# A change to a kernel

A Trainium2 kernel in raw Bass. Each change is traced through the code before it is run; then its result is given, and at the end why.

## The inputs

From the reference program:

~~~python
D_MODEL = 2048
BATCH = 1
SEQ = 256
DEPTH = 1
DEC_BATCH = 8
DEC_SEQ = 4
PAST_LEN = 1024
PAGE_SIZE = 128
MIX_W = D_MODEL
ATT_W = MIX_W // 2
POOL_W = MIX_W - ATT_W
ATT_HEAD_DIM = 128
ATT_HEADS = ATT_W // ATT_HEAD_DIM
POOL_WINDOWS = (2, 4, 8, 16)
POOL_GROUP_W = POOL_W // len(POOL_WINDOWS)
POOL_HIST = max(POOL_WINDOWS) - 1
IN_W = 3 * ATT_W + ATT_HEADS + POOL_W
Q_BLOCK = 128
PEER_HEADS = 8
PEER_NKEYS = 128
PEER_EXPERTS = PEER_NKEYS * PEER_NKEYS
PEER_TOPK = 16
PEER_QDIM = 256
PEER_HALF = PEER_QDIM // 2
PEER_BLOCK = 128
NORM_EPS = 1e-6
NEG_INF = -1e30
kernel_name = 'fox_pool_peer_hybrid_step'
~~~

The reference program's inputs, by name, type and shape:

~~~text
x_prompt: float32 [1, 256, 2048]
x_sample: float32 [8, 4, 2048]
c_prompt: float32 [1, 2048]
c_sample: float32 [8, 2048]
cache_k: float32 [1, 80, 128, 8, 128]
cache_v: float32 [1, 80, 128, 8, 128]
cache_logf: float32 [1, 80, 128, 8]
state_pool: float32 [1, 8, 15, 1024]
page_table: int32 [8, 8]
w_ada: float32 [1, 2048, 12288]
b_ada: float32 [1, 12288]
g_pre_mix: float32 [1, 2048]
g_post_mix: float32 [1, 2048]
g_pre_ffn: float32 [1, 2048]
g_post_ffn: float32 [1, 2048]
w_in: float32 [1, 2048, 4104]
b_f: float32 [1, 8]
w_pool: float32 [1, 4, 256, 256]
pool_scale: float32 [1, 1024]
w_out: float32 [1, 2048, 2048]
w_peer_q: float32 [1, 2048, 2048]
peer_subkeys: float32 [1, 8, 2, 128, 128]
peer_u: float32 [1, 16384, 2048]
peer_v: float32 [1, 16384, 2048]
~~~

## The kernel

This version passes the check below. Parts that the changes do not touch are left out, as marked.

~~~python
import numpy as np
import concourse.bass as bass
from concourse import mybir
F32 = mybir.dt.float32
U32 = mybir.dt.uint32
I32 = mybir.dt.int32
ALU = mybir.AluOpType
ACT = mybir.ActivationFunctionType
AX_X = mybir.AxisListType.X
P = 128
D = 2048
KC = D // P
NP_TOK, NB, NQ = 256, 8, 4
NS_TOK = NB * NQ
NT = NP_TOK + NS_TOK
ND = NT - P
NROW = 1 + NB
HEADS, HD = 8, 128
PAGES = 8
POOL_PAGES = 80
HIST = 15
WINDOWS = (2, 4, 8, 16)
SK = 128
TOPK = 16
SLOTS = 8
EPS = 1e-6
NEG = -1e30
LOWEST = -3.0e38
C_ID, C_ONE, C_NTRI, C_NONE, C_MASK, C_SUF = 0, 128, 256, 384, 512, 768
C_NT32, C_MNEW, C_IOTA, C_RC, C_PART, C_FOLD, C_END = 896, 928, 992, 1120, 1184, 1185, 1313
R_C, R_BADA, R_G, R_PS, R_BF, R_WF, R_END = 0, 144, 240, 304, 312, 320, 448
PHASES = [("ada01", 4, "AAAAAAAA"), ("p", 2, "WAWAWAWA"), ("q", 2, "WAWAWAWA"), ("kv0", 4, "WKKWKKAA"),
          ("kv1", 4, "WKKWKKAA"), ("v", 4, "VVVVVVVV"), ("out", 4, "OAOAOAOA"), ("ada5", 2, "AAAAAAAA"),
          ("peer", 68, "DDDDGGGG")]
DENSE = 4
Q_TILES, KEYS = KC, SK
class Phase:
    def __init__(self, rounds, kinds, used0, loads, gathers):
        self.rounds, self.kinds, self.used0 = rounds, kinds, used0
        self.gathers = [k in "KVG" for k in kinds]
        self.inc = [32 if k in "KV" else 16 for k in kinds]
        self.base = [(gathers if g else loads)[r] for r, g in enumerate(self.gathers)]
def ring_plan():
    plan, used, loads, gathers = {}, 1, [0] * SLOTS, [0] * SLOTS
    for name, rounds, kinds in PHASES:
        ph = plan[name] = Phase(rounds, kinds, used, loads, gathers)
        for r in range(SLOTS):
            (gathers if ph.gathers[r] else loads)[r] += rounds * ph.inc[r]
        used += rounds
    return plan
PLAN = ring_plan()
class Order:
    def __init__(self, eng, sem):
        self.eng, self.sem, self.base, self.k = eng, sem, 0, 0
    def __call__(self, ins):
        self.k += 1
        ins.then_inc(self.sem, 1)
        self.eng.wait_ge(self.sem, self.base + self.k)
    def enter(self, i, per, first=0):
        self.start, self.per = self.base + self.k - first * per, per
        self.base, self.k = self.start + i * per, 0
    def leave(self, count):
        assert self.k == self.per, (self.k, self.per)
        self.base, self.k = self.start + count * self.per, 0
def build(nc, x_t, cst_in, prm_in, w_ada, w_in, w_out, w_pq, cache_k, cache_v, cache_f, pages_bc, pages_col,
# ... lines 66 to 69 left out
    hT = sb("hT", [P, KC, NT], F32)
    big = sb("big", [P, 48 * NT + 6656 + 3 * HEADS * HD], F32)
# ... lines 72 to 75 left out
    cst = sb("cst", [P, C_END], F32)
# ... lines 77 to 86 left out
    PS = nc.alloc_psum_tensor("PS", [P, 8, 512], F32)
    psum_flat = PS[:, :, :].rearrange("p a b -> p (a b)")
    ident, ones = cst[:, C_ID:C_ID + P], cst[:, C_ONE:C_ONE + P]
# ... lines 90 to 103 left out
    NA = 8 * (HIST + NP_TOK)
    NX = NA + 8 * NB * (HIST + NQ)
    def ext(prompt, sample):
        return (prompt.rearrange("p (c t) -> p c t", c=8), sample.rearrange("p (c b t) -> p c b t", c=8, b=NB))
# ... lines 108 to 118 left out
    PT = [work[:, 5432 + 384 * n:5432 + 384 * (n + 1)] for n in range(2)]
# ... lines 120 to 122 left out
    PnT = work[0:32, 6264:6520].rearrange("p (g m) -> p g m", g=2)
    lfrows = work[0:NS_TOK, 6520:6648]
    PTs = hF[:, 0:2048].rearrange("p (g n m) -> p g n m", g=2, n=PAGES)
    Og = work[:, 0:2048].rearrange("p (g n) -> p g n", g=2)
    W = big[:, 0:KEYS * ND].rearrange("p (n t) -> p n t", t=ND)
    skT = big[:, 9728:11776].rearrange("p (k n) -> p k n", k=KC)
    q2T = big[:, 11776:16384].rearrange("p (k t) -> p k t", k=KC)
    scr = big[:, 16384:18432]
    small = big[:, 18432:20480]
    FREE_Q, FREE_SCR = 9728 // ND, 16384 // ND
    h2n = vF[:, 0:D]
    act, gate0, gate2s = (vF[:, 2048 + n * P:2176 + n * P] for n in range(3))
    lists = vF[:, 2432:2432 + 3 * ND].rearrange("p (c t) -> p c t", c=3)
    e1d, e2d, gate1, e1s, e2s = (cst[:, C_NTRI + n * P:C_NTRI + (n + 1) * P] for n in range(5))
    v16 = small[:, 0:256].rearrange("p (k n) -> p k n", n=TOPK)
    i16 = small[:, 256:512].bitcast(U32).rearrange("p (k n) -> p k n", n=TOPK)
    i16f = small[:, 512:768].rearrange("p (k n) -> p k n", n=TOPK)
    top = small[:, 768:896].rearrange("p (h n) -> p h n", n=TOPK)
    sel, sela, selb = (small[:, 896 + n * P:1024 + n * P].bitcast(U32).rearrange("p (h n) -> p h n", n=TOPK)
                       for n in range(3))
    saf, sbf, e1t, e2t = (small[:, 1280 + n * P:1408 + n * P] for n in range(4))
    eidx = small[:, 1792:1920]
    gsum = mxs[:, 0:8]
    grec = mxs[:, 8:16]
    fss = mxs[:, 16:19]
    iota = cst[:, C_IOTA:C_IOTA + P]
    hits2 = [hT[:, 4 * n:4 * n + 4, 0:P] for n in range(2)]
    hits1 = [hT[:, 8 + 2 * n:10 + 2 * n, 0:P].rearrange("p a (c i) -> p a c i", c=2) for n in range(2)]
    spreads = [hT[:, n, P:2 * P] for n in range(3)]
    fT = hT
    def sem(name):
        return nc.alloc_semaphore(name)
    landed = [sem(f"landed{n}") for n in range(SLOTS)]
    gathered = [sem(f"gathered{n}") for n in range(SLOTS)]
    used = [sem(f"used{n}") for n in range(SLOTS)]
    emptied = [sem(f"emptied{n}") for n in range(7)]
    (x_in, cst_ready, prm_ready, pages_in, hist_ready, wpool_ready, sk_ready, out_done) = map(sem, (
        "x_in", "cst_ready", "prm_ready", "pages_in", "hist_ready", "wpool_ready", "sk_ready", "out_done"))
    dve_own = sem("dve_own")
    sq_ready, ssq_done, var_ready, std_ready = map(sem, ("sq_ready", "ssq_done", "var_ready", "std_ready"))
    sqsum_ready, h2mul_ready = sem("sqsum_ready"), sem("h2mul_ready")
    biasT_done, bias_kept, k_kept = sem("biasT_done"), sem("bias_kept"), sem("k_kept")
    ada_summed, cstage_ready = sem("ada_summed"), sem("cstage_ready")
    silu_ready, adanat_kept, adaT_done, ada_kept = map(sem, ("silu_ready", "adanat_kept", "adaT_done", "ada_kept"))
    pgidx_ready, lfg_in, lfpT_done, lfp_kept, suf_done, suf_kept = map(sem, (
        "pgidx_ready", "lfg_in", "lfpT_done", "lfp_kept", "suf_done", "suf_kept"))
    h_ready, lf_done, lfabs_ready, lfexp_ready, lfu_ready, lfln_ready, lf_ready = map(sem, (
        "h_ready", "lf_done", "lfabs_ready", "lfexp_ready", "lfu_ready", "lfln_ready", "lf_ready"))
    kv_sent, pool_sent, pstage_ready = sem("kv_sent"), sem("pool_sent"), sem("pstage_ready")
    qz_ready, new_done, newmax_ready, negmax_ready, exp_ready = map(sem, (
        "qz_ready", "new_done", "newmax_ready", "negmax_ready", "exp_ready"))
    vnT_done, vn_kept, pooled_ready, pmap_done = map(sem, ("vnT_done", "vn_kept", "pooled_ready", "pmap_done"))
    sample_done = sem("sample_done")
    vn1_kept, a1_ready, hact_ready, zT_done, z_kept = map(sem, ("vn1_kept", "a1_ready", "hact_ready", "zT_done", "z_kept"))
    s_done, smax_ready, p_exp, p_ready, pT_done, pT_kept, att_done, att_kept = map(sem, (
        "s_done", "smax_ready", "p_exp", "p_ready", "pT_done", "pT_kept", "att_done", "att_kept"))
    psT_done, psT_kept, den_ready, og_kept, oT_done, oT_kept = map(sem, (
        "psT_done", "psT_kept", "den_ready", "og_kept", "oT_done", "oT_kept"))
    x1_ready, h2_ready, h2T_done, h2n_kept = map(sem, ("x1_ready", "h2_ready", "h2T_done", "h2n_kept"))
    sc_done, sc_read, gsub_ready, gexp_ready = map(sem, ("sc_done", "sc_read", "gsub_ready", "gexp_ready"))
    uidx_ready, act_ready, gelu_ready, f_ready, fT_done, fT_kept, y_ready = map(sem, (
        "uidx_ready", "act_ready", "gelu_ready", "f_ready", "fT_done", "fT_kept", "y_ready"))
    gates_ready, lists_done, lists_kept, hits_ready, gw_done, w_ready = map(sem, (
        "gates_ready", "lists_done", "lists_kept", "hits_ready", "gw_done", "w_ready"))
    sums_ready, folded, fvar_ready, froot_ready, spread_ready, fcopy_ready, quarter_ready = map(sem, (
        "sums_ready", "folded", "fvar_ready", "froot_ready", "spread_ready", "fcopy_ready", "quarter_ready"))
    UNITS = 2 * HEADS
    OUT_FILLS = (15, 15, 6, 4)
    PEER = PLAN["peer"]
    GROUPS = ND // 4
    SCORES_AT, LISTS_AT, EXP_AT, HITS_AT = (12, 40), 82, (60, 80), (88, 4)
    def dense_slot(n):
        return n % DENSE, n // DENSE
    def gather_slot(n):
        return DENSE + n % (SLOTS - DENSE), n // (SLOTS - DENSE)
    U0, V0 = Q_TILES, Q_TILES + KEYS
    FILLS_U = (23, 23, 14)
    TILE_ROWS = (P, P, NS_TOK)
    TILE_COLS = [(0, P), (P, 2 * P), (2 * P, NT)]
    def arrived(eng, ph, r, i):
        eng.wait_ge((gathered if ph.gathers[r] else landed)[r], i * ph.inc[r] + (ph.base[r] + ph.inc[r]))
    block = nc.Block()
    blk = block.__enter__()
    @blk.sync
    def _(sp):
        for r in range(SLOTS):
            sp.sem_inc(used[r], 1)
        sp.dma_start(prm[:, :], prm_in).then_inc(prm_ready, 16)
        sp.dma_start(cst[:, :], cst_in).then_inc(cst_ready, 16)
        def stream(phase, tile_of, start=0, end=None):
            ph = PLAN[phase]
            with sp.Fori(start, end or ph.rounds) as i:
                for r in range(SLOTS):
                    if not ph.gathers[r]:
                        kind = ph.kinds[r]
                        sp.wait_ge(used[r], i + ph.used0)
                        sp.dma_start(ring[:, r, :], tile_of(kind, ph.kinds[:r].count(kind), i)).then_inc(landed[r], 16)
# ... lines 220 to 234 left out
        for b in range(2):
            sp.wait_ge(emptied[b], 1 + OUT_FILLS[b])
        sp.wait_ge(used[1], PLAN["v"].used0 + 4)
        sp.dma_start(kv_out, uT[:, 8:24, :]).then_inc(kv_sent, 16)
# ... lines 239 to 242 left out
        def stream_dense(table, first, count):
            with sp.Fori(0, count // DENSE) as i:
                for r in range(DENSE):
                    sp.wait_ge(used[r], i + (PEER.used0 + first // DENSE))
                    sp.dma_start(ring[:, r, :], table[i * DENSE + r]).then_inc(landed[r], 16)
# ... lines 248 to 286 left out
        def gather_rows(table, first, n0, n1):
            for n in range(n0, n1):
                r, i = gather_slot(first + n)
                pool.wait_ge(used[r], PEER.used0 + i)
                pool.indirect_dma_start(
                    out=ring[:, r, :], out_offset=None, in_=table,
                    in_offset=bass.IndirectOffsetOnAxis(ap=uidx[:, n:n + 1], axis=0)).then_inc(gathered[r], 16)
# ... lines 294 to 298 left out
    def _(a):
        fn = nc.scalar.activation
# ... lines 301 to 304 left out
        a.wait_ge(x_in, 16)
        fn(hT[:, :, :], xT[:, :, :], ACT.Square).then_inc(sq_ready, 1)
        def root(n, c0=0, c1=NT):
            a.wait_ge(var_ready, n + 1)
            fn(rstd[:, c0:c1], rstd[:, c0:c1], ACT.Sqrt).then_inc(std_ready, 1)
        def keep_adanat(count, bank=7):
            a.wait_ge(ada_summed, count)
            fn(ada_nat[:, :], PS[:, bank, :], ACT.Copy).then_inc(adanat_kept, 1)
        keep_adanat(1)
        root(0)
# ... lines 315 to 319 left out
        a.wait_ge(zT_done, 1)
        fn(rstd[0:HEADS, :], PS[0:HEADS, 6, 0:NT], ACT.Copy).then_inc(z_kept, 1)
        a.wait_ge(lfabs_ready, 1)
        fn(lfs[:, 1], lfs[:, 1], ACT.Exp).then_inc(lfexp_ready, 1)
        a.wait_ge(lfu_ready, 1)
        fn(lfs[:, 3], lfs[:, 2], ACT.Ln).then_inc(lfln_ready, 1)
        def evacuate(phase, kind, chunk0, banks, one):
            ph = PLAN[phase]
            slots = [r for r in range(SLOTS) if ph.kinds[r] == kind]
            with a.Fori(0, ph.rounds) as i:
                for n, r in enumerate(slots):
                    a.wait_ge(used[r], i + (ph.used0 + 1))
                    bank = n % banks
                    one(i * len(slots) + (chunk0 + n), bank).then_inc(emptied[bank], 1)
        def keep_u(n, bank):
            return fn(uT[:, bass.ds(n, 1), :], PS[:, bank:bank + 1, 0:NT], ACT.Copy)
        def sampled_exp(g):
            a.wait_ge(negmax_ready, g + 1)
            fn(Pnat[:, g, :], Pnat[:, g, :], ACT.Exp, bias=mxs[:, 64 + g:65 + g],
               accum_out=mxs[:, 66 + g:67 + g]).then_inc(exp_ready, 1)
            fn(Snew[:, g, :], Snew[:, g, :], ACT.Exp, bias=mxs[:, 64 + g:65 + g],
               accum_out=mxs[:, 68 + g:69 + g]).then_inc(exp_ready, 1)
        def keep_psT(g):
            a.wait_ge(psT_done, g + 1)
            fn(PTs[:, g].rearrange("p (a b) m -> p a (b m)", a=2), PS[:, 2:4, :], ACT.Copy)
            fn(PnT[:, g, :], PS[0:32, 6, P * g:P * (g + 1)], ACT.Copy).then_inc(psT_kept, 1)
        evacuate("p", "W", 24, 4, keep_u)
        evacuate("q", "W", 0, 4, keep_u)
        keep_adanat(3)
        evacuate("kv0", "W", 8, 2, keep_u)
        for n in range(8):
            a.wait_ge(pmap_done, n + 1)
            fn(mixT[:, 8 + n, :], PS[:, n % 3, 0:NT], ACT.Copy,
               scale=prm[:, R_PS + n:R_PS + n + 1]).then_inc(emptied[n % 3], 1)
        sampled_exp(0)
        a.wait_ge(pool_sent, 16)
# ... lines 356 to 359 left out
        a.wait_ge(vnT_done, 2)
        fn(vnat[:, 1, :].rearrange("p (a b) -> p a b", a=2), PS[:, 4:6, :], ACT.Copy).then_inc(vn1_kept, 1)
        def keep_og(g):
            a.wait_ge(used[7], PLAN["v"].used0 + 2 * (g + 1))
            fn(Og[:, g, :].rearrange("p (a b) -> p a b", a=2), PS[:, 6:8, :], ACT.Copy,
               scale=mxs[:, 72 + g:73 + g]).then_inc(og_kept, 1)
        def keep_pT(h):
            a.wait_ge(pT_done, 2 * h + 2)
            if h >= 2:
                a.wait_ge(att_done, h - 1)
            fn(PT[h % 2], PS[:, 2 + h % 2, 0:384], ACT.Copy).then_inc(pT_kept, 1)
        def keep_att(h):
            a.wait_ge(att_done, h + 1)
            fn(mixT[:, h, 0:NP_TOK], PS[:, 4 + h % 2, 0:NP_TOK], ACT.Copy).then_inc(att_kept, 1)
        for u in range(UNITS + 5):
            if u < UNITS:
# ... lines 376 to 392 left out
        def keep_m(n, bank):
            keep_u(n, bank)
            return fn(uT[:, bass.ds(n + KC, 1), :], PS[:, bank:bank + 1, 0:NT], ACT.Square)
# ... lines 396 to 398 left out
        for g in range(4):
            a.wait_ge(x1_ready, g + 1)
            fn(hT[:, 4 * g:4 * g + 4, :], xT[:, 4 * g:4 * g + 4, :], ACT.Square).then_inc(sq_ready, 1)
        root(2)
        for g in range(4):
# ... lines 404 to 407 left out
        def keep_q(n, bank):
            return fn(q2T[:, n, :], PS[:, bank, 0:NT], ACT.Copy)
        for n in range(Q_TILES):
            r, i = dense_slot(n)
            bank = 5 + n % 2 if n < 4 else (n - 4) % 3
            a.wait_ge(used[r], PEER.used0 + i + 1)
            keep_q(n, bank).then_inc(emptied[bank], 1)
            if n == 1:
                a.wait_ge(h2T_done, 1)
                fn(h2n.rearrange("p (a b) -> p a b", a=4), PS[:, 0:4, :], ACT.Copy).then_inc(h2n_kept, 1)
            if n == 3:
                keep_adanat(6)
        def exp_gates(t):
            a.wait_ge(gsub_ready, t + 1)
            g = (gate0, gate1, gate2s)[t][0:TILE_ROWS[t], :]
            fn(g, g, ACT.Exp).then_inc(gexp_ready, 1)
        for n in range(KEYS):
            r, i = dense_slot(U0 + n)
            if n == EXP_AT[0]:
                exp_gates(0)
                exp_gates(1)
            if n == EXP_AT[1]:
                exp_gates(2)
            if n == FREE_Q:
                a.wait_ge(sc_done, 6)
            if n == FREE_SCR:
                a.wait_ge(lists_kept, 1)
            a.wait_ge(used[r], PEER.used0 + i + 1)
            fn(W[:, n, :], PS[:, n % 3, 0:ND], ACT.Gelu).then_inc(emptied[n % 3], 1)
        a.wait_ge(act_ready, 1)
        fn(act, act, ACT.Gelu).then_inc(gelu_ready, 1)
        r, i = dense_slot(V0 + KEYS - 1)
        a.wait_ge(used[r], PEER.used0 + i + 1)
        fn(ring[:, 0, :], psum_flat[:, 0:D], ACT.Square, accum_out=fss[:, 1:2]).then_inc(sums_ready, 1)
        fn(ring[:, 1, 0:512], PS[:, 4, :], ACT.Square, accum_out=fss[:, 2:3]).then_inc(sums_ready, 1)
        a.wait_ge(f_ready, 1)
        fn(ring[:, 2, :], h2n, ACT.Square, accum_out=fss[:, 0:1]).then_inc(sums_ready, 1)
        a.wait_ge(fvar_ready, 1)
        fn(fss, fss, ACT.Sqrt).then_inc(froot_ready, 1)
        a.wait_ge(sample_done, 1)
        fn(fT[:, :, NP_TOK:NT].rearrange("p (j c) m -> p j c m", c=4),
           PS[:, 6, :].rearrange("p (c j m) -> p j c m", c=4, j=4), ACT.Copy).then_inc(fT_kept, 1)
    @blk.tensor
    def _(pe):
        mm = nc.tensor.matmul
        fills = [0] * 7
        def ada_edge(opening, bank=7):
            for j in range(4):
                last = mm(PS[32 * j:32 * j + NROW, bank, :], mask2[:, 0:NROW], cst[:, 0:512],
                          start=opening, stop=not opening, skip_group_check=True)
            if not opening:
                last.then_inc(ada_summed, 1)
        def ada_tile(ph, r, i, c_rows, bank=7):
            arrived(pe, ph, r, i)
            for j in range(4):
                last = mm(PS[32 * j:32 * j + NROW, bank, :], c_rows, ring[:, r, 512 * j:512 * (j + 1)],
                          start=False, stop=False, skip_group_check=True)
            last.then_inc(used[r], 1)
        def turn_ada(count, bank=7):
            pe.wait_ge(adanat_kept, count)
            for c in range(4):
                last = nc.tensor.transpose(PS[:, bank, P * c:P * c + P], ada_nat[:, P * c:P * c + P], ident)
            last.then_inc(adaT_done, 1)
        def log_forget_turn():
            pe.wait_ge(lfg_in, 16)
            for h in range(HEADS):
                last = nc.tensor.transpose(PS[:, 5, 64 * h:64 * h + 64], lfg[:, P * h:P * h + P], ident[0:64, 0:64])
            last.then_inc(lfpT_done, 1)
        def log_forget_sums():
            pe.wait_ge(lfp_kept, 1)
            mm(PS[:, 5, :], suffix, lfp, start=True, stop=False)
            mm(PS[:, 5, :], ones, lfsuf, start=False, stop=True).then_inc(suf_done, 1)
        def log_forget_rows():
            pe.wait_ge(suf_kept, 1)
            for g in range(2):
                for n in range(PAGES):
                    last = nc.tensor.transpose(PS[:, (0, 2)[g] + n // 4, P * (n % 4):P * (n % 4) + P],
                                               bias[:, g, n, :], ident)
            last.then_inc(biasT_done, 1)
# ... lines 487 to 514 left out
        def chunk(ph, r, i, bank, fill, src, groups_ready=None):
            pe.wait_ge(emptied[bank], fill)
            arrived(pe, ph, r, i)
            for k in range(KC):
                if groups_ready is not None and k % 4 == 0:
                    pe.wait_ge(groups_ready, k // 4 + 1)
                last = mm(PS[:, bank, 0:NT], ring[:, r, P * k:P * (k + 1)], src[:, k, :],
                          start=(k == 0), stop=(k == KC - 1))
            last.then_inc(used[r], 1)
        def four_and_four(phase, src, staged):
            ph = PLAN[phase]
            with pe.Fori(0, ph.rounds) as i:
                for r in range(SLOTS):
                    if r % 2 == 0:
                        chunk(ph, r, i, r // 2, i + (fills[r // 2] + 1), src)
                    else:
                        if r == 1:
                            pe.wait_ge(cstage_ready, i + (staged + 1))
                        ada_tile(ph, r, i, cstage[:, r // 2, :])
            for b in range(4):
                fills[b] += ph.rounds
        def k_slots(ph, g, i, pair, r):
            for m in (r, r + 1):
                arrived(pe, ph, m, i)
            for h in range(HEADS):
                for b in range(4):
                    at = P * h + 1024 * (b % 2)
                    last = mm(PS[32 * b:32 * b + 32, 4 + pair, 0:P], qz[:, h, 4 * g + b, :],
                              ring[:, r + b // 2, at:at + P],
                              start=(h == 0), stop=(h == HEADS - 1), skip_group_check=True)
                    if h == HEADS - 1 and b % 2:
                        last.then_inc(used[r + b // 2], 1)
# ... lines 547 to 556 left out
        for g in range(2):
# ... lines 558 to 569 left out
            if g == 0:
                for b in range(2):
                    pe.wait_ge(emptied[b], fills[b] + 1)
                for gg in range(2):
                    for h in range(HEADS):
# ... lines 575 to 582 left out
                for n in range(8):
                    w, dc, bank = n // 2, n % 2, n % 3
                    pe.wait_ge(emptied[bank], fills[bank] + 1)
                    fills[bank] += 1
                    for c in range(2):
# ... lines 588 to 592 left out
        def turn_sampled_p(g):
            for n in range(PAGES):
                nc.tensor.transpose(PS[:, 2 + n // 4, P * (n % 4):P * (n % 4) + P], Pnat[:, g, P * n:P * n + P], ident)
            nc.tensor.transpose(PS[0:32, 6, P * g:P * (g + 1)], Snew[:, g, :], ident).then_inc(psT_done, 1)
        pe.wait_ge(newmax_ready, 1)
        pe.wait_ge(exp_ready, 2)
        pe.wait_ge(emptied[2], fills[2] + 1)
        turn_sampled_p(0)
        for b in range(2):
            pe.wait_ge(emptied[b], fills[b] + 1)
        pe.wait_ge(k_kept, 9)
        for t, rows in enumerate(TILE_ROWS):
# ... lines 605 to 611 left out
        def scores(u):
            h, qt = u // 2, u % 2
            mm(PS[:, qt, 0:P * (qt + 1)], uT[:, h, P * qt:P * qt + P], uT[:, 8 + h, 0:P * (qt + 1)],
               start=True, stop=False, skip_group_check=True)
            mm(PS[:, qt, 0:P * (qt + 1)], lfs[:, 5, 0, h:h + 1].broadcast_to([P, P]),
               cst[:, C_NTRI:C_NTRI + P * (qt + 1)], start=False, stop=False, skip_group_check=True)
            if qt:
                mm(PS[:, qt, P:2 * P], lfs[:, 5, 1, h:h + 1].broadcast_to([P, P]), negtri,
                   start=False, stop=False, skip_group_check=True)
            mm(PS[:, qt, P * qt:P * (qt + 1)], ident, mask2[:, P:2 * P],
               start=False, stop=True, skip_group_check=True).then_inc(s_done, 1)
        def turn_p(u):
            h, qt = u // 2, u % 2
            pe.wait_ge(p_ready, u + 1)
            if qt == 0 and h >= 2:
                pe.wait_ge(pT_kept, h - 1)
            if qt == 0:
                last = nc.tensor.transpose(PS[:, 2 + h % 2, 0:P], S_sb[u % 4][:, 0:P], ident)
            else:
                nc.tensor.transpose(PS[:, 2 + h % 2, P:2 * P], S_sb[u % 4][:, 0:P], ident)
                last = nc.tensor.transpose(PS[:, 2 + h % 2, 2 * P:3 * P], S_sb[u % 4][:, P:2 * P], ident)
            last.then_inc(pT_done, 1)
        def attend(h):
            pe.wait_ge(pT_kept, h + 1)
            if h >= 2:
                pe.wait_ge(att_kept, h - 1)
            bank = 4 + h % 2
            mm(PS[:, bank, 0:2 * P], vnat[:, 0, P * h:P * h + P], PT[h % 2][:, 0:2 * P],
               start=True, stop=False, skip_group_check=True)
            mm(PS[:, bank, P:2 * P], vnat[:, 1, P * h:P * h + P], PT[h % 2][:, 2 * P:3 * P],
               start=False, stop=True, skip_group_check=True).then_inc(att_done, 1)
# ... lines 643 to 691 left out
        pe.wait_ge(sqsum_ready, 1)
        mm(PS[:, 6, 0:NT], ones, sqsum, start=True, stop=True).then_inc(ssq_done, 1)
        turn_ada(5)
        ph = PLAN["ada5"]
# ... lines 696 to 706 left out
        def key_scores(t, h0=0, h1=HEADS):
            rows = TILE_ROWS[t]
            for k in range(2 * h0, 2 * h1):
                last = mm(PS[0:rows, 4 + k // 4, P * (k % 4):P * (k % 4) + P], q2T[:, k, P * t:P * t + rows],
                          skT[:, k, :], start=True, stop=True)
            last.then_inc(sc_done, 1)
        def keys_filled(banks):
            for b in banks:
                pe.wait_ge(emptied[b], fills[b] + 1)
        pe.wait_ge(sk_ready, 16)
        for n in range(Q_TILES):
# ... lines 718 to 743 left out
        def turn_lists():
            pe.wait_ge(gates_ready, 1)
            for c, (tile1, sample) in enumerate(((e1d, e1s), (e2d, e2s), (gate1, gate2s))):
                nc.tensor.transpose(PS[:, 3, ND * c:ND * c + P], tile1, ident)
                last = nc.tensor.transpose(PS[:, 3, ND * c + P:ND * (c + 1)], sample[0:NS_TOK, :],
                                           ident[0:NS_TOK, 0:NS_TOK])
            last.then_inc(lists_done, 1)
        def spread_gates(g):
            pe.wait_ge(hits_ready, g + 1)
            if g >= 2:
                pe.wait_ge(w_ready, g - 1)
            for q in range(4):
                last = mm(PS[:, 5 + g % 2, 64 * q:64 * q + 64], hits2[g % 2][:, q, :], hits1[g % 2][:, q // 2, q % 2, :],
                          start=True, stop=True)
            last.then_inc(gw_done, 1)
        assert tuple(fills[0:3]) == FILLS_U
        for n in range(KEYS):
            r, i = dense_slot(U0 + n)
            bank = n % 3
            if n == SCORES_AT[0]:
                pe.wait_ge(sc_read, 4)
                key_scores(1)
            if n == SCORES_AT[1]:
                pe.wait_ge(sc_read, 5)
                key_scores(2)
            if n == LISTS_AT:
                turn_lists()
            if 0 <= n - HITS_AT[0] < GROUPS:
                spread_gates(n - HITS_AT[0])
            pe.wait_ge(emptied[bank], fills[bank] + 1)
            fills[bank] += 1
            arrived(pe, PEER, r, i)
            for k in range(KC):
                last = mm(PS[:, bank, 0:ND], ring[:, r, P * k:P * (k + 1)], hT[:, k, P:NT],
                          start=(k == 0), stop=(k == KC - 1))
            last.then_inc(used[r], 1)
        keys_filled(range(3))
        pe.wait_ge(lists_kept, 1)
        pe.wait_ge(w_ready, GROUPS)
        for n in range(KEYS):
            r, i = dense_slot(V0 + n)
            if 0 <= n - HITS_AT[1] < GROUPS:
                spread_gates(GROUPS + n - HITS_AT[1])
            if n == KEYS // 2:
                pe.wait_ge(w_ready, 2 * GROUPS)
            arrived(pe, PEER, r, i)
            for j in range(4):
                mm(PS[:, j, :], W[:, n, 0:P], ring[:, r, 512 * j:512 * (j + 1)],
                   start=(n == 0), stop=(n == KEYS - 1), skip_group_check=True)
            for j in range(4):
                last = mm(PS[32 * j:32 * j + 32, 4, :], W[:, n, P:ND], ring[:, r, 512 * j:512 * (j + 1)],
                          start=(n == 0), stop=(n == KEYS - 1), skip_group_check=True)
            last.then_inc(used[r], 1)
        pe.wait_ge(sums_ready, 2)
# ... lines 798 to 814 left out
    def _(dve):
        own = Order(dve, dve_own)
        v = nc.vector
        def norm(n, c0=0, c1=NT, bank=6, meanwhile=None):
            dve.wait_ge(ssq_done, n + 1)
            v.tensor_scalar(rstd[:, c0:c1], PS[:, bank, 0:c1 - c0], 1.0 / D, EPS, ALU.mult,
                            ALU.add).then_inc(var_ready, 1)
            if meanwhile:
                meanwhile()
            dve.wait_ge(std_ready, n + 1)
            own(v.reciprocal(rstd[:, c0:c1], rstd[:, c0:c1]))
        def rows9(a, n=NQ):
            return a[:, :, 1:NROW].unsqueeze(3).broadcast_to([P, KC, NB, n])
        def by_batch(a):
            return a.rearrange("p k (b i) -> p k b i", i=NQ)
        def over_tokens(c0=0, c1=NT):
            return rstd[:, c0:c1].unsqueeze(1).broadcast_to([P, KC, c1 - c0])
        def keep_ada(count, n, bank=7):
            dve.wait_ge(adaT_done, count)
            return v.tensor_tensor(
                adaT[:, bass.ds(n * KC, KC), :].rearrange("p (j c) n -> p c j n", c=4),
                PS[:, bank, :].rearrange("p (c j n) -> p c j n", c=4, j=4)[:, :, :, 0:NROW],
                b_ada[:, bass.ds(n * KC, KC)].rearrange("p (j c) -> p c j", c=4).unsqueeze(3)
                .broadcast_to([P, 4, 4, NROW]), ALU.add).then_inc(ada_kept, 1)
        def gain(n):
            return gains[:, n, :].unsqueeze(2).broadcast_to([P, KC, NROW])
        def stage_c(phase, k0, n):
            ph = PLAN[phase]
            with dve.Fori(0, ph.rounds) as i:
                dve.wait_ge(used[7], i + ph.used0)
                v.tensor_copy(cstage[:, 0:n, :], cT[:, bass.ds(i * n + k0, n), :]).then_inc(cstage_ready, 1)
# ... lines 846 to 890 left out
        own(v.tensor_tensor(lfs[0:32, 0, 2, :], PS[0:32, 5, 16:24], bf[0:32], ALU.add))
        v.scalar_tensor_tensor(lfs[:, 1], lfs[:, 0], -1.0, lfs[:, 0], ALU.mult, ALU.min).then_inc(lfabs_ready, 1)
        dve.wait_ge(lfexp_ready, 1)
        own(v.tensor_scalar(lfs[:, 2], lfs[:, 1], 1.0, None, ALU.add))
        own(v.tensor_scalar(lfs[:, 4], lfs[:, 2], -1.0, None, ALU.add))
        own(v.tensor_tensor(lfs[:, 4], lfs[:, 1], lfs[:, 4], ALU.subtract))
        v.tensor_scalar(lfs[:, 5], lfs[:, 0], 0.0, None, ALU.min).then_inc(lfu_ready, 1)
        own(v.reciprocal(lfs[:, 1], lfs[:, 2]))
        own(v.tensor_tensor(lfs[:, 4], lfs[:, 4], lfs[:, 1], ALU.mult))
# ... lines 900 to 907 left out
        for b in range(4):
            dve.wait_ge(emptied[b], 1 + 2)
        dve.wait_ge(hist_ready, 16)
        (pa, sa) = extA
# ... lines 912 to 938 left out
        for b in range(4):
            dve.wait_ge(emptied[b], 1 + 4)
        own(v.tensor_scalar(uT[:, 0:8, :], uT[:, 0:8, :], float(HD) ** -0.5, None, ALU.mult))
        for h in range(HEADS):
# ... lines 943 to 946 left out
        for g in range(2):
            ph = PLAN[f"kv{g}"]
            with dve.Fori(0, ph.rounds) as i:
# ... lines 950 to 952 left out
                at = work[:, bass.ds(i * 256 + (3384 + 1024 * g), 256)].rearrange("p (a b) -> p a b", a=2)
                v.tensor_tensor(at, PS[:, 4:6, 0:P], at, ALU.add).then_inc(k_kept, 1)
            if g == 0:
                dve.wait_ge(new_done, 1)
# ... lines 957 to 971 left out
        def before_exp(u):
            dve.wait_ge(s_done, u + 1)
            own(v.tensor_reduce(mxs[:, 32 + u:33 + u], PS[:, u % 2, 0:P * (1 + u % 2)], AX_X, ALU.max))
            v.tensor_scalar(mxs[:, u:u + 1], mxs[:, 32 + u:33 + u], -1.0, None, ALU.mult).then_inc(smax_ready, 1)
        def after_exp(u):
            buf = S_sb[u % 4][:, 0:P * (1 + u % 2)]
            dve.wait_ge(p_exp, u + 1)
            own(v.reciprocal(mxs[:, 48 + u:49 + u], mxs[:, 16 + u:17 + u]))
            v.tensor_scalar(buf, buf, mxs[:, 48 + u:49 + u], None, ALU.mult).then_inc(p_ready, 1)
# ... lines 981 to 1002 left out
        with dve.Fori(0, ph.rounds) as i:
# ... lines 1004 to 1006 left out
            for n in range(4):
                dve.wait_ge(emptied[n], i + (OUT_FILLS[n] + 2))
                own(v.tensor_tensor(sqsum, sqsum, uF[:, bass.ds(i * (4 * NT) + (KC + n) * NT, NT)], ALU.add))
            own.leave(ph.rounds)
# ... lines 1011 to 1029 left out
        for k in range(KC):
            last = v.scalar_tensor_tensor(hT[:, k, 0:NP_TOK], xT[:, k, 0:NP_TOK], A2[:, k, 0:1],
                                          rstd[:, 0:NP_TOK], ALU.mult, ALU.mult)
            if k % 4 == 3:
                last.then_inc(h2mul_ready, 1)
        def choose(t, h0=0, h1=HEADS):
            hs, nh, ks = slice(h0, h1), h1 - h0, range(2 * h0, 2 * h1)
            n = TILE_ROWS[t]
# ... lines 1038 to 1108 left out
        def gates(t):
            n = TILE_ROWS[t]
            g3 = (gate0, gate1, gate2s)[t].rearrange("p (h n) -> p h n", n=TOPK)[0:n]
            dve.wait_ge(gexp_ready, t + 1)
            own(v.tensor_reduce(gsum[0:n], g3, AX_X, ALU.add))
            own(v.reciprocal(grec[0:n], gsum[0:n]))
            own(v.tensor_tensor(g3, g3, grec[0:n].unsqueeze(2).broadcast_to([n, HEADS, TOPK]), ALU.mult))
        def expert_products(n0, n1):
            for n in range(n0, n1):
                r, i = gather_slot(n)
                arrived(dve, PEER, r, i)
                v.scalar_tensor_tensor(ring[:, r, :], ring[:, r, :], 1.0, h2n, ALU.mult, ALU.mult,
                                       accum_out=act[:, n:n + 1]).then_inc(used[r], 1)
        def expert_sums(n0, n1):
            for n in range(n0, n1):
                r, i = gather_slot(P + n)
                arrived(dve, PEER, r, i)
                if n:
                    before, j = gather_slot(P + n - 1)
                    dve.wait_ge(used[before], PEER.used0 + j + 1)
                v.scalar_tensor_tensor(h2n, ring[:, r, :], act[:, n:n + 1], h2n, ALU.mult,
                                       ALU.add).then_inc(used[r], 1)
        def find_hits(g):
            half, t0, b = g // GROUPS, 4 * (g % GROUPS), g % 2
            if g >= 2:
                dve.wait_ge(gw_done, g - 1)
            v.tensor_tensor(hits2[b], iota.unsqueeze(1).broadcast_to([P, 4, P]),
                            lists[:, 1, t0:t0 + 4].unsqueeze(2).broadcast_to([P, 4, P]), ALU.is_equal)
            quad = hits1[b]
            own(v.tensor_tensor(quad, iota[:, 64 * half:64 * half + 64].unsqueeze(1).unsqueeze(1)
                                .broadcast_to([P, 2, 2, 64]),
                                lists[:, 0, t0:t0 + 4].rearrange("p (a c) -> p a c", a=2).unsqueeze(3)
                                .broadcast_to([P, 2, 2, 64]), ALU.is_equal))
            v.tensor_tensor(quad, quad, lists[:, 2, t0:t0 + 4].rearrange("p (a c) -> p a c", a=2).unsqueeze(3)
                            .broadcast_to([P, 2, 2, 64]), ALU.mult).then_inc(hits_ready, 1)
        def weigh(g):
            half, t0 = g // GROUPS, 4 * (g % GROUPS)
            dve.wait_ge(gw_done, g + 1)
            at = W[:, 64 * half:64 * half + 64, t0:t0 + 4]
            v.tensor_tensor(at, at, PS[:, 5 + g % 2, 0:256].rearrange("p (q i) -> p i q", q=4),
                            ALU.mult).then_inc(w_ready, 1)
        def kept_keys(count):
            for b in range(3):
                dve.wait_ge(emptied[b], 1 + FILLS_U[b] + (count - b + 2) // 3)
        def spread(step, n0, n1, parts):
            n, at = len(parts) + 1, n0
            for m in range(n):
                to = n0 + (n1 - n0) * (m + 1) // n
                if to > at:
                    step(at, to)
                at = to
                if m < n - 1:
                    next(parts[m])
        for _ in choose(0, 0, 1):
            pass
        dve.wait_ge(h2n_kept, 1)
        expert_products(0, 4)
        for _ in choose(0, 1, 2):
            pass
        keep_ada(6, 5)
        dve.wait_ge(ada_kept, 7)
        own(v.tensor_tensor(G2, G2, gain(3), ALU.mult))
        expert_products(4, 14)
        middle = choose(0, 2, 5)
        spread(expert_products, 14, 28, [middle] * 6)
        for _ in middle:
            pass
        spread(expert_products, 28, 52, [choose(0, 5, 8)] * 7)
        spread(expert_products, 52, 76, [choose(1)] * 7)
        spread(expert_products, 76, 98, [choose(2)] * 7)
        gates(0)
        gates(1)
        expert_products(98, 102)
        gates(2)
        dve.sem_inc(gates_ready, 1)
        expert_products(102, 104)
        dve.wait_ge(lists_done, 1)
        own(v.tensor_copy(lists, PS[:, 3, 0:3 * ND].rearrange("p (c t) -> p c t", c=3)))
        dve.sem_inc(lists_kept, 1)
        r, i = dense_slot(Q_TILES - 1)
        dve.wait_ge(used[r], PEER.used0 + i + 1)
        kept_keys(KEYS // 2)
        for g in range(GROUPS):
            find_hits(g)
            if 104 + g < P:
                expert_products(104 + g, 105 + g)
            if 104 + g == P - 1:
                dve.wait_ge(used[gather_slot(P - 1)[0]], PEER.used0 + gather_slot(P - 1)[1] + 1)
                dve.sem_inc(act_ready, 1)
            if g:
                weigh(g - 1)
        weigh(GROUPS - 1)
        own(v.memset(h2n, 0.0))
        dve.wait_ge(gelu_ready, 1)
        own(v.tensor_tensor(act, gate0, act, ALU.mult))
        kept_keys(KEYS)
        for g in range(GROUPS, 2 * GROUPS):
            find_hits(g)
            expert_sums(g - GROUPS, g - GROUPS + 1)
            if g > GROUPS:
                weigh(g - 1)
        weigh(2 * GROUPS - 1)
        expert_sums(GROUPS, P)
        r, i = gather_slot(2 * P - 1)
        dve.wait_ge(used[r], PEER.used0 + i + 1)
        dve.sem_inc(f_ready, 1)
        r, i = dense_slot(V0 + KEYS - 1)
        dve.wait_ge(used[r], PEER.used0 + i + 1)
        dve.wait_ge(sums_ready, 1)
        v.tensor_copy(ring[:, 3, :], psum_flat[:, 0:D]).then_inc(fcopy_ready, 1)
        dve.wait_ge(sums_ready, 2)
        v.tensor_copy(ada_nat[:, :], PS[:, 4, :]).then_inc(fcopy_ready, 1)
# ... lines 1221 to 1229 left out
        def add_tile(c0, k0, k1):
            for k in range(k0, k1):
                last = v.scalar_tensor_tensor(xT[:, k, c0:c0 + P], PS[:, k // 4, P * (k % 4):P * (k % 4) + P],
                                              G2[:, k, 0:1], xT[:, k, c0:c0 + P], ALU.mult, ALU.add)
            return last
# ... lines 1235 to 1269 left out
def kernel(x_prompt, x_sample, c_prompt, c_sample, cache_k, cache_v, cache_logf, state_pool, page_table,
# ... lines 1271 to 1274 left out
    def arr(a):
        return np.ascontiguousarray(np.asarray(a))
    def cols(a):
        return arr(a).reshape(-1, P, a.shape[1]).transpose(1, 0, 2)
    def tiles(w):
        w = arr(w)
        return arr(w.reshape(KC, P, -1, P).transpose(2, 1, 0, 3).reshape(-1, P, D))
# ... lines 1282 to 1317 left out
    args = {n: nc.dram_tensor(n, a.shape, mybir.dt.from_np(a.dtype), kind="ExternalInput").ap()
            for n, a in arrays.items()}
    args.update({n: nc.dram_tensor(n, s, F32, kind="ExternalOutput").ap() for n, s in outs.items()})
# ... lines 1321 to 1335 left out
~~~

## The check

Each version is built for the chip and then run in the instruction-level simulator with its race detector on. The run must end, and the outputs must be finite and agree with the reference within bounds. A version can fail by a data race, a semaphore race, a deadlock, NaN or inf, wrong values, a read of memory that it has not written, or a refusal by the build. The simulator fills memory that was never written with NaN and refuses most reads of bytes that still belong to an earlier tile. The race detector takes semaphore waits and drains, with what follows from them, as order. Queue order serves between TensorE's matmuls and transposes, except in the row-tile case below; on another engine it does not order a compute instruction's write after an earlier compute instruction's read, whatever the distance. It also counts as data races, when nothing orders them, two engines on one PSUM bank and 32-partition quadrant, reads included; two matmuls from different row tiles of one tiling mode into one bank and quadrant; and two Pool instructions in which different Q7 cores both read or both write the same 16 partitions, the cores being counted from each operand's start partition. A wait on an engine's compute instruction covers its earlier compute instructions. Most reads of SBUF or PSUM bytes last written under another tensor's name are refused, padding included.

## Change 1, to the kernel above

~~~diff
--- before.py
+++ after.py
@@ -129,11 +129,12 @@
     q2T = big[:, 11776:16384].rearrange("p (k t) -> p k t", k=KC)
     scr = big[:, 16384:18432]
     small = big[:, 18432:20480]
-    FREE_Q, FREE_SCR = 9728 // ND, 16384 // ND
+    FREE_Q = 9728 // ND
     h2n = vF[:, 0:D]
     act, gate0, gate2s = (vF[:, 2048 + n * P:2176 + n * P] for n in range(3))
     lists = vF[:, 2432:2432 + 3 * ND].rearrange("p (c t) -> p c t", c=3)
     e1d, e2d, gate1, e1s, e2s = (cst[:, C_NTRI + n * P:C_NTRI + (n + 1) * P] for n in range(5))
+    fresh = cst[:, C_NTRI:C_NTRI + 4 * ND].rearrange("p (n t) -> p n t", n=4)
     v16 = small[:, 0:256].rearrange("p (k n) -> p k n", n=TOPK)
     i16 = small[:, 256:512].bitcast(U32).rearrange("p (k n) -> p k n", n=TOPK)
     i16f = small[:, 512:768].rearrange("p (k n) -> p k n", n=TOPK)
@@ -147,7 +148,7 @@
     fss = mxs[:, 16:19]
     iota = cst[:, C_IOTA:C_IOTA + P]
     hits2 = [hT[:, 4 * n:4 * n + 4, 0:P] for n in range(2)]
-    hits1 = [hT[:, 8 + 2 * n:10 + 2 * n, 0:P].rearrange("p a (c i) -> p a c i", c=2) for n in range(2)]
+    hits1 = [hT[:, 8 + 4 * n:12 + 4 * n, 0:P] for n in range(2)]
     spreads = [hT[:, n, P:2 * P] for n in range(3)]
     fT = hT
     def sem(name):
@@ -184,13 +185,15 @@
         "uidx_ready", "act_ready", "gelu_ready", "f_ready", "fT_done", "fT_kept", "y_ready"))
     gates_ready, lists_done, lists_kept, hits_ready, gw_done, w_ready = map(sem, (
         "gates_ready", "lists_done", "lists_kept", "hits_ready", "gw_done", "w_ready"))
+    ones_set, fresh_used = map(sem, ("ones_set", "fresh_used"))
     sums_ready, folded, fvar_ready, froot_ready, spread_ready, fcopy_ready, quarter_ready = map(sem, (
         "sums_ready", "folded", "fvar_ready", "froot_ready", "spread_ready", "fcopy_ready", "quarter_ready"))
     UNITS = 2 * HEADS
     OUT_FILLS = (15, 15, 6, 4)
     PEER = PLAN["peer"]
     GROUPS = ND // 4
-    SCORES_AT, LISTS_AT, EXP_AT, HITS_AT = (12, 40), 82, (60, 80), (88, 4)
+    SCORES_AT, LISTS_AT, EXP_AT, HITS_AT = (12, 38), 78, (56, 75), 84
+    LATE, GELU_AT, SUMS_AT = 84, HITS_AT + 34, 35
     def dense_slot(n):
         return n % DENSE, n // DENSE
     def gather_slot(n):
@@ -430,12 +433,20 @@
                 exp_gates(2)
             if n == FREE_Q:
                 a.wait_ge(sc_done, 6)
-            if n == FREE_SCR:
+            if n == LATE:
                 a.wait_ge(lists_kept, 1)
+                fn(W[:, LATE:KEYS, :], ones[:, 0:1].unsqueeze(2).broadcast_to([P, KEYS - LATE, ND]),
+                   ACT.Copy).then_inc(ones_set, 1)
+            if n == GELU_AT:
+                a.wait_ge(act_ready, 1)
+                fn(act, act, ACT.Gelu).then_inc(gelu_ready, 1)
             a.wait_ge(used[r], PEER.used0 + i + 1)
-            fn(W[:, n, :], PS[:, n % 3, 0:ND], ACT.Gelu).then_inc(emptied[n % 3], 1)
-        a.wait_ge(act_ready, 1)
-        fn(act, act, ACT.Gelu).then_inc(gelu_ready, 1)
+            if n < LATE:
+                fn(W[:, n, :], PS[:, n % 3, 0:ND], ACT.Gelu).then_inc(emptied[n % 3], 1)
+            else:
+                if n >= LATE + 4:
+                    a.wait_ge(fresh_used, n - LATE - 3)
+                fn(fresh[:, n % 4, :], PS[:, n % 3, 0:ND], ACT.Gelu).then_inc(emptied[n % 3], 1)
         r, i = dense_slot(V0 + KEYS - 1)
         a.wait_ge(used[r], PEER.used0 + i + 1)
         fn(ring[:, 0, :], psum_flat[:, 0:D], ACT.Square, accum_out=fss[:, 1:2]).then_inc(sums_ready, 1)
@@ -753,7 +764,7 @@
             if g >= 2:
                 pe.wait_ge(w_ready, g - 1)
             for q in range(4):
-                last = mm(PS[:, 5 + g % 2, 64 * q:64 * q + 64], hits2[g % 2][:, q, :], hits1[g % 2][:, q // 2, q % 2, :],
+                last = mm(PS[:, 5 + g % 2, P * q:P * (q + 1)], hits2[g % 2][:, q, :], hits1[g % 2][:, q, :],
                           start=True, stop=True)
             last.then_inc(gw_done, 1)
         assert tuple(fills[0:3]) == FILLS_U
@@ -768,8 +779,8 @@
                 key_scores(2)
             if n == LISTS_AT:
                 turn_lists()
-            if 0 <= n - HITS_AT[0] < GROUPS:
-                spread_gates(n - HITS_AT[0])
+            if 0 <= n - HITS_AT < GROUPS:
+                spread_gates(n - HITS_AT)
             pe.wait_ge(emptied[bank], fills[bank] + 1)
             fills[bank] += 1
             arrived(pe, PEER, r, i)
@@ -782,10 +793,8 @@
         pe.wait_ge(w_ready, GROUPS)
         for n in range(KEYS):
             r, i = dense_slot(V0 + n)
-            if 0 <= n - HITS_AT[1] < GROUPS:
-                spread_gates(GROUPS + n - HITS_AT[1])
-            if n == KEYS // 2:
-                pe.wait_ge(w_ready, 2 * GROUPS)
+            if n == LATE:
+                pe.wait_ge(fresh_used, KEYS - LATE)
             arrived(pe, PEER, r, i)
             for j in range(4):
                 mm(PS[:, j, :], W[:, n, 0:P], ring[:, r, 512 * j:512 * (j + 1)],
@@ -1129,24 +1138,27 @@
                 v.scalar_tensor_tensor(h2n, ring[:, r, :], act[:, n:n + 1], h2n, ALU.mult,
                                        ALU.add).then_inc(used[r], 1)
         def find_hits(g):
-            half, t0, b = g // GROUPS, 4 * (g % GROUPS), g % 2
+            t0, b = 4 * g, g % 2
             if g >= 2:
                 dve.wait_ge(gw_done, g - 1)
             v.tensor_tensor(hits2[b], iota.unsqueeze(1).broadcast_to([P, 4, P]),
                             lists[:, 1, t0:t0 + 4].unsqueeze(2).broadcast_to([P, 4, P]), ALU.is_equal)
-            quad = hits1[b]
-            own(v.tensor_tensor(quad, iota[:, 64 * half:64 * half + 64].unsqueeze(1).unsqueeze(1)
-                                .broadcast_to([P, 2, 2, 64]),
-                                lists[:, 0, t0:t0 + 4].rearrange("p (a c) -> p a c", a=2).unsqueeze(3)
-                                .broadcast_to([P, 2, 2, 64]), ALU.is_equal))
-            v.tensor_tensor(quad, quad, lists[:, 2, t0:t0 + 4].rearrange("p (a c) -> p a c", a=2).unsqueeze(3)
-                            .broadcast_to([P, 2, 2, 64]), ALU.mult).then_inc(hits_ready, 1)
+            for q in range(4):
+                last = v.tensor_scalar(hits1[b][:, q, :], iota, lists[:, 0, t0 + q:t0 + q + 1],
+                                       lists[:, 2, t0 + q:t0 + q + 1], ALU.is_equal, ALU.mult)
+            last.then_inc(hits_ready, 1)
         def weigh(g):
-            half, t0 = g // GROUPS, 4 * (g % GROUPS)
+            t0 = 4 * g
             dve.wait_ge(gw_done, g + 1)
-            at = W[:, 64 * half:64 * half + 64, t0:t0 + 4]
-            v.tensor_tensor(at, at, PS[:, 5 + g % 2, 0:256].rearrange("p (q i) -> p i q", q=4),
+            if g:
+                dve.wait_ge(fresh_used, min(g, GROUPS - 2))
+            at = W[:, :, t0:t0 + 4]
+            v.tensor_tensor(at, at, PS[:, 5 + g % 2, :].rearrange("p (q i) -> p i q", q=4),
                             ALU.mult).then_inc(w_ready, 1)
+        def blend(n):
+            dve.wait_ge(emptied[n % 3], FILLS_U[n % 3] + n // 3 + 2)
+            dve.wait_ge(w_ready, n - LATE + 1 if n - LATE < GROUPS - 2 else GROUPS)
+            v.tensor_tensor(W[:, n, :], W[:, n, :], fresh[:, n % 4, :], ALU.mult).then_inc(fresh_used, 1)
         def kept_keys(count):
             for b in range(3):
                 dve.wait_ge(emptied[b], 1 + FILLS_U[b] + (count - b + 2) // 3)
@@ -1173,42 +1185,45 @@
         spread(expert_products, 14, 28, [middle] * 6)
         for _ in middle:
             pass
-        spread(expert_products, 28, 52, [choose(0, 5, 8)] * 7)
-        spread(expert_products, 52, 76, [choose(1)] * 7)
-        spread(expert_products, 76, 98, [choose(2)] * 7)
+        spread(expert_products, 28, 50, [choose(0, 5, 8)] * 7)
+        spread(expert_products, 50, 72, [choose(1)] * 7)
+        spread(expert_products, 72, 93, [choose(2)] * 7)
         gates(0)
         gates(1)
-        expert_products(98, 102)
+        expert_products(93, 97)
         gates(2)
         dve.sem_inc(gates_ready, 1)
-        expert_products(102, 104)
+        expert_products(97, 99)
         dve.wait_ge(lists_done, 1)
         own(v.tensor_copy(lists, PS[:, 3, 0:3 * ND].rearrange("p (c t) -> p c t", c=3)))
         dve.sem_inc(lists_kept, 1)
         r, i = dense_slot(Q_TILES - 1)
         dve.wait_ge(used[r], PEER.used0 + i + 1)
-        kept_keys(KEYS // 2)
+        kept_keys(LATE)
         for g in range(GROUPS):
             find_hits(g)
-            if 104 + g < P:
-                expert_products(104 + g, 105 + g)
-            if 104 + g == P - 1:
+            if g >= 2:
+                blend(LATE + g - 2)
+            if 99 + g < P:
+                expert_products(99 + g, 100 + g)
+            if 99 + g == P - 1:
                 dve.wait_ge(used[gather_slot(P - 1)[0]], PEER.used0 + gather_slot(P - 1)[1] + 1)
                 dve.sem_inc(act_ready, 1)
+                own(v.memset(h2n, 0.0))
+            if g == SUMS_AT:
+                dve.wait_ge(gelu_ready, 1)
+                own(v.tensor_tensor(act, gate0, act, ALU.mult))
+            if g >= SUMS_AT:
+                expert_sums(g - SUMS_AT, g - SUMS_AT + 1)
+            if g == 1:
+                dve.wait_ge(ones_set, 1)
             if g:
                 weigh(g - 1)
         weigh(GROUPS - 1)
-        own(v.memset(h2n, 0.0))
-        dve.wait_ge(gelu_ready, 1)
-        own(v.tensor_tensor(act, gate0, act, ALU.mult))
-        kept_keys(KEYS)
-        for g in range(GROUPS, 2 * GROUPS):
-            find_hits(g)
-            expert_sums(g - GROUPS, g - GROUPS + 1)
-            if g > GROUPS:
-                weigh(g - 1)
-        weigh(2 * GROUPS - 1)
-        expert_sums(GROUPS, P)
+        for n in range(LATE + GROUPS - 2, KEYS):
+            blend(n)
+            expert_sums(GROUPS - SUMS_AT + n - (LATE + GROUPS - 2), GROUPS - SUMS_AT + n - (LATE + GROUPS - 2) + 1)
+        expert_sums(GROUPS - SUMS_AT + KEYS - (LATE + GROUPS - 2), P)
         r, i = gather_slot(2 * P - 1)
         dve.wait_ge(used[r], PEER.used0 + i + 1)
         dve.sem_inc(f_ready, 1)
~~~

### Trace

1. Hunks in order.
- Layout: `FREE_SCR` goes; `fresh` = cst columns 256:896 as four [P,160] buffers; `hits1[n]` becomes hT rows 8+4n..11+4n, columns 0:128.
- Semaphores `ones_set` and `fresh_used`; positions (12,38), 78, (56,75), 84; LATE 84, GELU_AT 118, SUMS_AT 35.
- ScalarE: at n=84 fills W[:,84:128,:] with ones; from 84 the Gelu goes to `fresh`; Gelu of `act` moves to n=118.
- TensorE: `spread_gates` writes 512 columns of bank 5 or 6; 40 groups at n=84..123; the value phase waits `fresh_used` 44 at n=84.
- VectorE: `find_hits` with four `tensor_scalar`, full-width `weigh`, new `blend`, product ranges shifted, the second pass of groups removed.

2. Sizes. NT=288, ND=160, GROUPS=40, KEYS=128. `fresh` needs 4*160=640 columns, 256..896, ending exactly at C_NT32, below iota at 992. It overlays e1d, e2d, gate1, e1s, e2s. Their last printed readers are the transposes in `turn_lists`. VectorE waits `lists_done` before the copy and increments `lists_kept` after it; ScalarE waits `lists_kept` at n=84 before any `fresh` write. The later `act` product uses `gate0`, which lies in vF. The overlay is ordered and keeps the name cst. No SBUF is added, and the two extra semaphores leave the total below the 256 on the core, of which some are reserved.

3. The ones fill. Is W[:,84:128,:] (big 13440:20480) free at n=84? It covers the tail of q2T, then scr and small. q2T is read by `key_scores`; `a.wait_ge(sc_done, 6)` at n=60 precedes. scr and small belong to `choose` (partly left out), whose VectorE work precedes the list copy, and `own` on that copy covers earlier VectorE instructions before `lists_kept`. The same wait guarded scr and small before, later in the loop; now it guards the whole range. The input `ones[:, 0:1].unsqueeze(2)` is [P,1,1] broadcast to [P,44,160], cst columns 128..256, outside `fresh`. An SBUF read with zero steps and a contiguous SBUF fp32 write are legal operands.

4. Can the shifted positions lock? TensorE at 12 needs `sc_read` 4, at 38 `sc_read` 5; both come from `choose(0)` and `choose(1)` reading scores already made. ScalarE at 56 needs `gsub_ready` 2, after TensorE has passed 38 (it must have issued key 55 for ScalarE to get there). At 75 it needs the third, from `choose(2)`, fed at 38. TensorE at 78 needs `gates_ready`, which needs the exponentials at 75; keys to 77 are already issued. ScalarE at 84 needs `lists_kept`, which follows 78. No cycle here.

5. First trips of the group loop. `kept_keys(84)` waits 1+FILLS+28 on each bank: (84+2)//3=28, 85//3=28, 84//3=28. Keys 0..83 suffice, and TensorE issues all of them before it waits `hits_ready` 1 at n=84. g=0: `find_hits(0)`. g=1: `find_hits(1)`, `ones_set`, then `weigh(0)` waits `gw_done` 1. All of W[:,:,0:4] is then written: 84 Gelu rows and 44 rows of ones.
g=2: `find_hits(2)` waits `gw_done` 1; `blend(84)` waits `emptied[0]` at FILLS+28+2, which is 1+FILLS+29, the increment of key 84 itself, and `w_ready` 1; then `weigh(1)` waits `fresh_used` 1.

6. Does VectorE order `blend` against `weigh`, which overlap in W? At iteration g, `blend(84+g-2)` waits `w_ready` g-1, and weigh(0..g-2) have been issued. `weigh(g-1)` waits `fresh_used` min(g-1,38), and blends of iterations 2..g number g-1. At g=20: blend(102) waits 19, weigh(19) waits 19. At g=39: blend(121) waits 38, weigh(38) waits 38. After the loop weigh(39) waits 38. blend(122..127) wait `w_ready` 40. Both directions carry explicit waits. Different weighs touch different token columns, different blends different key rows.

7. Values. For late keys, W begins at 1, each token column is multiplied once by its gate sum and each row once by its Gelu. Every row is blended once: 38 in the loop plus 6, giving 44, the count TensorE waits for. Early rows get Gelu times gate. Multiplication order changes only rounding.

8. `fresh` reuse. Key 88 overwrites buffer 0 and waits `fresh_used` 1, that is blend(84), its reader. Key 127 waits 40, blend(123), buffer 3. That closes reuse.
Could TensorE, ScalarE and VectorE form a cycle? Mid trip g=20: find_hits needs spread(18) at n=102; blend(102) needs key 102 kept; ScalarE 102 needs `fresh_used` 15, long met. TensorE 103 does spread(19), needing `hits_ready` 20 and `w_ready` 18, both from earlier iterations; weigh(19) needs that spread, then is free. Last: weigh(39) needs spread(39) at n=123, whose earlier key 122 needs key 119 kept (`fresh_used` 32). ScalarE 126 needs 39, blend(122), which needs weigh(39). Progress exists at each point.

9. Does the Gelu of `act` stall? `act_ready` comes at 99+g=127, g=28, after a wait on the last product's `used`. VectorE at g=35 has just had blend(117), then waits `gelu_ready`. ScalarE, having finished 117, reaches the top of 118 and runs Gelu before its own wait on key 118. It closes. Product ranges run 0,4,14,28,50,72,93,97,99, then one per g up to 127, with no gap. `spread` still takes seven parts of the same generators.

10. h2n is cleared at g=28, after the wait that covers all products, and `own` waits for the memset. Sums: indices 0..4 at g=35..39, 5..10 beside blends 122..127, then 11..127. Each nonzero index waits for its predecessor. The gathers depend on `used` from this same stream; part of the Pool code is left out, and printed `gather_rows` brings no wait on the changed semaphores.

11. `find_hits` operands: iota [P,128], two [P,1] fp32 pointer scalars, is_equal then mult; the Trainium skill's page on scalar operands requires only one shared dtype for two such scalars. `hits_ready` on the fourth covers the previous four writes. hT rows 12..15 are new here: Q-tile matmuls read them, and `used` of slot 15 is waited before find_hits(0); the h2n transposes are covered by `h2n_kept`. Key matmuls read columns 128:288 only. Reuse of buffer b waits `gw_done` g-1.

12. PSUM: 4*128 fp32 fill exactly one 2 KiB bank. Each matmul starts and stops by itself, so the bank-wide clearing of written-bits described by the Trainium skill's PSUM page harms nothing. spread(g) waits `w_ready` g-1, so weigh(g-2) has left the bank. Score readers of banks 5 and 6 precede `hits_ready` 1 on VectorE. `p (q i) -> p i q` gives [P,128,4], matching W[:,:,t0:t0+4].

13. The value phase: `keys_filled` covers Gelu rows, `w_ready` 40 the weights, `fresh_used` 44 at n=84 the late rows; for n<84 no blend touches the row. The removed `w_ready` 80 is replaced by these, and `kept_keys(KEYS)` on VectorE by `kept_keys(LATE)` and the `emptied` wait in `blend`. Banks 5 and 6 are free earlier than before.

14. Weighing: no fault was found. The riskiest new access is `blend` over rows that `weigh` also rewrites; `dve.wait_ge(fresh_used, min(g, GROUPS - 2))` together with the `w_ready` wait closes it. Remaining doubt sits in omitted lines of `choose` and Pool. A pass is forecast.

Verdict before the run: it passes the check (chance of passing: 88 in 100).

### Result

The version passed the check. It also gave the right result on a Trainium2 chip.

## Why change 1 passed

A near version failed with a data race:

~~~text
RaceCondition: Single-core race (core 0)
READ(big) without proper synchronization with prior op WRITE(big) which is DVE instruction #1138, but this READ is only synchronized with DVE instructions through #1137.
Prior Instruction I-10463 : DVE TensorTensor wait:S[fresh_used]>=38 out=[dt.float32@big_set+156:[[23552, 128], [160, 128], [1, 4]]] in=[dt.float32@big_set+156:[[23552, 128], [160, 128], [1, 4]], dt.float32@PS_set+3072:[[4096, 128], [1, 128], [128, 4]]] op=AluOpType.mult  update:S[w_ready]++1
[cut]
~~~

From that version to this one:

~~~diff
--- before.py
+++ after.py
@@ -1158,5 +1158,5 @@
         def blend(n):
             dve.wait_ge(emptied[n % 3], FILLS_U[n % 3] + n // 3 + 2)
-            dve.wait_ge(w_ready, min(GROUPS, n - LATE + 1))
+            dve.wait_ge(w_ready, n - LATE + 1 if n - LATE < GROUPS - 2 else GROUPS)
             v.tensor_tensor(W[:, n, :], W[:, n, :], fresh[:, n % 4, :], ALU.mult).then_inc(fresh_used, 1)
         def kept_keys(count):
~~~

The change splits the late rows of `W` (keys 84 to 127) between two VectorE writers. `weigh(g)` rewrites four token columns of all 128 rows; `blend(n)` rewrites one whole row. Each `blend` therefore reads columns that every earlier `weigh` wrote. The message shows the checker requires a wait here, although both run on VectorE. A skill page also says that the DRAIN does not make a same-engine read-after-write safe.

Inside the loop, `blend(84+k)` follows weigh(0..k), so `n - LATE + 1` is enough. After `weigh(GROUPS - 1)` the pattern breaks. `blend(122)` follows all 40 weighs, yet `min(GROUPS, n - LATE + 1)` gives only 39.

The near version's message matches this. The prior write starts at column 156, reads PSUM offset 3072 (bank 6) and waits `fresh_used` 38: that is `weigh(39)`. The reader's own line is cut; it is `blend(122)`, the only trip whose wait the diff changes, since `blend(123)` already waits 40. Here `n - LATE` = 38 fails `< GROUPS - 2`, so the wait is 40.

The opposite direction is held by `dve.wait_ge(fresh_used, min(g, GROUPS - 2))`: weigh(1) to weigh(39) wait for every blend issued before them.

The trace in hindsight. Step 6 decided it: "blend(122..127) wait `w_ready` 40" is the value the near version lacked for key 122.

One statement is false. Step 11 says "`used` of slot 15"; `dense_slot(Q_TILES - 1)` gives ring slot 3, i=3, so the wait is on `used[3]` for Q tile 15. Its conclusion stands. The other numbers recount as stated.

Steps 3, 4 and 12 rested partly on `choose`, which is partly left out, and step 10 on unseen Pool code. The pass settles those doubts for the checker; the separate chip run gave the right result.

To carry over. When a loop alternates two overlapping read-modify-writes on VectorE and drains one after the loop, recount the first drained trip's wait: it must cover every earlier overlapping write, including one issued after the loop ended.
